# A change to a kernel

A Trainium2 kernel in raw Bass. Each change is traced through the code before it is run; then its result is given, and at the end why.

## The inputs

From the reference program:

~~~python
D_MODEL = 1024
BATCH = 1
SEQ = 512
DEPTH = 1
DEC_BATCH = 1
DEC_SEQ = 512
PAST_LEN = 128
GRID_W = 64
EPS = 1e-6
SSD_HEAD_DIM = 64
D_INNER = D_MODEL // 2
SSD_HEADS = D_INNER // SSD_HEAD_DIM
SSD_GROUPS = 2
SSD_STATE = 64
SSD_CHUNK = 128
CONV_W = 4
CONV_LEFT = (CONV_W - 1) // 2
CONV_CH = D_INNER + 2 * SSD_GROUPS * SSD_STATE
DT_MIN = 0.001
DT_MAX = 0.1
NA_HEADS = 4
NA_HEAD_DIM = D_MODEL // 16
NA_WIDTH = NA_HEADS * NA_HEAD_DIM
NA_MAX_KH = 8
NA_KW = 16
POOL_WINDOWS = (2, 4, 8, 16)
POOL_GROUPS = 4
POOL_WIDTH = D_MODEL - D_INNER - NA_WIDTH
POOL_GROUP_DIM = POOL_WIDTH // POOL_GROUPS
D_MIX = D_INNER + NA_WIDTH + POOL_WIDTH
D_IN = D_INNER + CONV_CH + 2 * SSD_HEADS + 3 * NA_WIDTH + POOL_WIDTH
SPLIT_POINTS = (D_INNER, D_INNER + CONV_CH, D_INNER + CONV_CH + 2 * SSD_HEADS, D_INNER + CONV_CH + 2 * SSD_HEADS + NA_WIDTH, D_INNER + CONV_CH + 2 * SSD_HEADS + 2 * NA_WIDTH, D_INNER + CONV_CH + 2 * SSD_HEADS + 3 * NA_WIDTH)
N_MEM = 256
~~~

The reference program's inputs, by name, type and shape:

~~~text
x_prompt: float32 [1, 512, 1024]
x_sample: float32 [1, 512, 1024]
mem_prompt: float32 [1, 256, 1024]
mem_sample: float32 [1, 256, 1024]
norm_mix: float32 [1, 1024]
w_in: float32 [1, 1024, 2320]
conv_w: float32 [1, 4, 768]
conv_b: float32 [1, 768]
dt_bias: float32 [1, 2, 8]
a_log: float32 [1, 2, 8]
d_skip: float32 [1, 8]
ssd_norm: float32 [1, 512]
na_q_norm: float32 [1, 64]
na_k_norm: float32 [1, 64]
na_rpb: float32 [1, 4, 15, 31]
pool_w: float32 [1, 4, 64, 64]
pool_scale: float32 [1, 256]
w_out: float32 [1, 1024, 1024]
norm_xa: float32 [1, 1024]
norm_mem: float32 [1, 1024]
w_xq: float32 [1, 1024, 512]
w_xkv: float32 [1, 1024, 1024]
xq_norm: float32 [1, 128]
xk_norm: float32 [1, 128]
w_xo: float32 [1, 512, 1024]
norm_ffn: float32 [1, 1024]
w_router_group: float32 [1, 1024, 4]
b_router_group: float32 [1, 4]
w_router_expert: float32 [1, 1024, 32]
b_router_expert: float32 [1, 32]
w_e_gate: float32 [1, 32, 1024, 256]
w_e_up: float32 [1, 32, 1024, 256]
w_e_down: float32 [1, 32, 256, 1024]
~~~

## The kernel

This version passes the check below. Parts that the changes do not touch are left out, as marked.

~~~python
from contextlib import ExitStack
import concourse.bass as bass
import numpy as np
from concourse import mybir
F32 = mybir.dt.float32
F32R = mybir.dt.float32r
F16 = mybir.dt.float16
BF16 = mybir.dt.bfloat16
I32 = mybir.dt.int32
U32 = mybir.dt.uint32
ALU = mybir.AluOpType
ACT = mybir.ActivationFunctionType
AX_X = mybir.AxisListType.X
P = 128
D = 1024
KT = D // P
SEQS = 2
T = 512
TPS = T // P
NT = SEQS * TPS
EPS = 1e-6
NEG = -1e30
SSD_H, SSD_P, SSD_G, SSD_N = 8, 64, 2, 64
D_INNER = SSD_H * SSD_P
CONV_W = 4
GRID_W, ROWS = 64, 8
NA_H, NA_D, NA_KW = 4, 64, 16
RPB_R, RPB_C = 15, 31
POOL_D = 64
# ... lines 30 to 33 left out
DE = 256
NO = (2 * NT * P - 1) // P
# ... lines 36 to 45 stand in the diff
ROUND = 2.0 ** 23
def timeline():
    tl = []
    def mixed(main, *others):
        for group in spread(main, *others):
            tl.extend(group)
    def spread(main, *others):
        n, out = len(main), []
        for i, step in enumerate(main):
            out.append(list(step if isinstance(step, list) else [step]))
            for o in others:
                for x in o[len(o) * i // n:len(o) * (i + 1) // n]:
                    out[-1] += x if isinstance(x, list) else [x]
        return out
    def quarters(u):
        return [("w", u, q) for q in range(4)]
    for s in range(SEQS):
        t0 = s * TPS
# ... lines 64 to 89 stand in the diff
    tl += [("xld", i) for i in range(TPS, NT)]
    for i in range(TPS):
# ... lines 92 to 133 stand in the diff
    for i in tiles:
        out.append([("hn1", st, i)] + ([("hn3", st, i - 1)] if i > tiles[0] else []) + [("hn2", st, i)])
    return out + [[("hn3", st, tiles[-1])]]
def ssd_groups(s):
    dec, y, out = ([(kind, s, c) for c in range(TPS)] for kind in ("sdec", "sy", "sout"))
    back = [[("sback", s, 1), dec[0]]]
    return back + [[y[0]], [dec[1], out[0]], [y[1]], [dec[2], out[1]], [y[2]], [dec[3], out[2]], [y[3]], [out[3]]]
# ... lines 141 to 172 left out
class Plan:
    def __init__(self):
        self.tl = timeline()
        self.place = {}
        self.nth = {}
        seen = {}
        for step in self.tl:
# ... lines 180 to 186 left out
        self.free_no, count = {}, [0] * N_BANKS
# ... lines 188 to 192 left out
        self.raws = []
        for step in self.tl:
            if step[0] == "w":
                self.raws.append(step)
            elif step[0] == "norm" and step[1] in ("mix", "mem"):
                self.raws.append(step)
# ... lines 199 to 205 stand in the diff
        self.hs_no = {x: i for i, x in enumerate(self.hs)}
    def own_release(self, step, j):
        kind = step[0]
        if kind == "hT" and step[1] != "ffn":
# ... lines 210 to 232 left out
    def ht_last(self, use):
        st, i = use[1], use[2]
        return {"mix": ("z", "z", i), "mem": ("mv", "mv", i), "out": ("out", "out", i, 1), "xa": ("hn1", "xq", i)}[st]
def encoder_layer(nc, dram, out):
    plan = Plan()
    TL = plan.tl
    ctx = ExitStack()
    with ctx:
        def sem(name):
            return ctx.enter_context(nc.semaphore(name))
# ... lines 243 to 251 left out
        z_dram = nc.dram_tensor("gate_scratch", (NT, P, D_INNER), F32).ap()
        hn_dram = nc.dram_tensor("ffn_rows", (NT * P, D), F32).ap()
        px_dram = nc.dram_tensor("partial_rows", (NT * P, D), F32).ap()
        stk = ExitStack()
        ctx.enter_context(stk)
        at = {}
        def sb(name, shape, dt=F32):
            t = stk.enter_context(nc.sbuf_tensor(name, shape, dt))
            at[name] = nc.sbuf_base - int(np.prod(shape[1:])) * 4
            return t
        x_sb = sb("x_sb", [P, NT, D])
        ident = sb("ident", [P, P])
# ... lines 264 to 283 left out
        cT = carve(T)
        btm = carve(TPS, P)
# ... lines 286 to 292 stand in the diff
        gain = sb("gain", [P, D])
        ssq = sb("ssq", [P, 64])
        ms = sb("ms", [P, 64])
        rs = sb("rs", [P, 64])
# ... lines 297 to 310 left out
        tri_in = y2[:, 0:2 * P].rearrange("p (a b) -> p a b", a=2)
        mask = y2[:, 2 * P:2 * P + 32]
# ... lines 313 to 315 left out
        cols = sb("cols", [P, 40])
        cw, cb = cols[:, 0:24].rearrange("p (m j) -> p m j", m=6), cols[:, 24:30]
        p_scale, ssd_g, g_na, g_xa = cols[:, 30:32], cols[:, 32:36], cols[:, 36:38], cols[:, 38:40]
        rows = sb("rows", [P, 40])
# ... lines 320 to 325 left out
        bias_in = sm("bias_in", [P, 2, 2, ROWS, 32])
        bias_ed = sm("bias_ed", [P, 2, 2, ROWS, 16])
# ... lines 328 to 333 left out
        pw_sb = sm("pw_sb", [P, 2, POOL_D])
        p_inv = sm("p_inv", [P, 2, 17])
# ... lines 336 to 348 left out
        dec = sm("dec", [P, 2, SSD_H, P])
# ... lines 350 to 366 left out
        xn_ffn = sb("xn_ffn", [P, D])
        gain_ffn = sb("gain_ffn", [P, D])
# ... lines 369 to 387 left out
        assert nc.sbuf_base <= LIMIT
        stk.close()
# ... lines 390 to 396 stand in the diff
        g_place = ("Wh0", "Wl0", "hTh", "hTl")
        egr = [se(f"egr{i}", [P, 2, KT, DE], b) for i, b in enumerate(g_place)]
        egl = [se(f"egl{i}", [P, 2, KT, DE], b, 0, F32R) for i, b in enumerate(g_place)]
        edr = [se(f"edr{i}", [P, 2, D], "xkT", 2 * K4 * i) for i in range(3)]
# ... lines 401 to 455 left out
        vals_done = sem("vals_done")
        vals_full = sem("vals_full")
# ... lines 458 to 464 stand in the diff
        dhi_done = sem("dhi_done")
        glo_done = sem("glo_done")
# ... lines 467 to 494 left out
        def further(eng, body, first=None):
            eng.wait_ge(count_done, 1)
            count = eng.value_load(ovi[0:1, NO:NO + 1], min_val=0, max_val=NO)
            with eng.If(count > 0):
                if first is not None:
                    first()
                with eng.Fori(0, NO) as b:
                    with eng.If(b < count):
# ... lines 503 to 509 stand in the diff
        rs_done = sem("rs_done")
        xn_done = sem("xn_done")
        high = sem("high")
        low = sem("low")
        x_ld = [sem(f"x_ld{s}") for s in range(SEQS)]
        x1 = sem("x1")
        x2 = sem("x2")
        hsq = sem("hsq")
# ... lines 518 to 535 stand in the diff
        nao_st = [sem(f"nao_st{s}") for s in range(SEQS)]
        po_st = [sem(f"po_st{s}") for s in range(SEQS)]
# ... lines 538 to 557 left out
        hn_st = sem("hn_st")
        named = {"low": low, "x1": x1, "x2": x2, "hnorm": hnorm, "o_low": o_low, "conv_sum": conv_sum, "zg_done": zg_done}
        def pb(step, j=0):
            return bank[plan.place[step, j] % N_BANKS]
        def wait_full(eng, step, j=0):
            n = plan.place[step, j]
            eng.wait_ge(full[n % N_BANKS], n // N_BANKS + 1)
        def wait_released(eng, step, j=0):
            own = plan.own_release(step, j)
            if own:
                eng.wait_ge(named[own[0]], own[1])
            else:
                n = plan.place[step, j]
                eng.wait_ge(free[n % N_BANKS], plan.free_no[step, j])
        def take(pe, step, j=0):
            n = plan.place[step, j]
            if n >= N_BANKS:
                wait_released(pe, *plan.use_at[n - N_BANKS])
            return bank[n % N_BANKS]
        def is_full(step, j=0):
            return full[plan.place[step, j] % N_BANKS]
# ... lines 579 to 588 stand in the diff
        def unit_w(u):
            return Wh[u % 2], Wl[u % 2]
        def nth(*step):
            return plan.nth[step]
# ... lines 593 to 640 left out
        def col_range(u):
            if u < 10:
                return {U_QK: ("w_in", OFF_Q, 512), U_V: ("w_in", OFF_V, 256), U_XS: ("w_in", OFF_XBC, 512),
                        U_Z: ("w_in", OFF_Z, 512)}[u % 5]
            return {U_MK: ("w_xkv", 0, 512), U_MV: ("w_xkv", 512, 512), U_OUT0: ("w_out", 0, 512),
                    U_OUT1: ("w_out", 512, 512), U_XQ: ("w_xq", 0, 512)}[u]
# ... lines 647 to 660 stand in the diff
                    if i == 0:
                        wait_released(sp, ("nav", 1, 3))
                        wait_released(sp, ("convT", 1, 3))
                    elif i == TPS:
                        sp.wait_ge(ssd_st[SEQS - 1], 16 * TPS)
# ... lines 666 to 676 stand in the diff
                        w = dram["w_in"][0][2 * q * P:(2 * q + 2) * P, :].rearrange("(k p) n -> p k n", p=P)
                        v = slot[:, :].rearrange("p (k n) -> p k n", k=2)
                        c = OFF_XBC + D_INNER
                        sp.dma_start(v[:, :, 0:256], w[:, :, c:c + 256]).then_inc(done, 16)
                        sp.dma_start(v[:, :, 256:512], w[:, :, OFF_U:OFF_U + 256]).then_inc(done, 16)
                    elif u < 10 and u % 5 == U_V:
                        w = dram["w_in"][0][2 * q * P:(2 * q + 2) * P, :].rearrange("(k p) n -> p k n", p=P)
                        v = slot[:, :].rearrange("p (k n) -> p k n", k=2)
                        sp.dma_start(v[:, :, 0:256], w[:, :, OFF_V:OFF_V + 256]).then_inc(done, 16)
                        sp.dma_start(v[:, :, 256:272], w[:, :, OFF_DT:OFF_DT + 16]).then_inc(done, 16)
# ... lines 687 to 690 left out
                    else:
                        name, c0, n = col_range(u)
                        for a in range(2):
                            k = 2 * q + a
                            sp.dma_start(slot[:, a * 512:(a + 1) * 512],
                                         dram[name][0][k * P:(k + 1) * P, c0:c0 + n]).then_inc(done, 16)
                else:
                    i = step[2]
                    if step[0] == "mixT":
                        if i % TPS == 0:
                            sp.wait_ge(ssd_st[i // TPS], 16 * TPS)
                            sp.wait_ge(nao_st[i // TPS], 16 * 2)
                            sp.wait_ge(po_st[i // TPS], 16 * 2)
                        src = mix_dram[i].rearrange("p k t -> p (k t)")
                    elif step[0] == "norm" and step[1] == "mem":
# ... lines 706 to 713 stand in the diff
                to = to[:, j, :, :] if j < 2 else to[:, :, :]
                sp.dma_start(to, w.rearrange("(p k) n -> p k n", p=P)).then_inc(done, 16)
            def load_in(n):
                if n > 3:
                    sp.wait_ge(g_used, n - 3)
                for j in range(2):
                    load_piece(expert(n), egr[n % 4], j, eg_ld[n % 4][j])
            def load_down(n):
                if n == 0:
                    wait_full(sp, ("xs1", NT - 1), 1)
                    wait_released(sp, ("xs1", NT - 1), 1)
                elif n == 1:
                    wait_full(sp, ("xav", NT - 1))
# ... lines 727 to 748 left out
            def more(b):
                e = sp.value_load(ovi[0:1, bass.ds(b, 1)], min_val=0, max_val=NE - 1)
                sp.wait_ge(d_used, b + NE)
# ... lines 752 to 755 left out
        def _(pe):
            def three(dst, ah, al, bh, bl, first, last):
                pe.matmul(dst, ah, bh, start=first, stop=False)
                pe.matmul(dst, ah, bl, start=False, stop=False)
                return pe.matmul(dst, al, bh, start=False, stop=last)
            def wait_ht(st, i):
# ... lines 762 to 789 stand in the diff
                    pe.wait_ge(const_ld, 16 * N_CONST)
                    pe.wait_ge(init, N_INIT)
                    pe.wait_ge(init_p, 2)
                if kind == "hT":
                    st, i = step[1], step[2]
                    pe.wait_ge(xn_done, 1 + nth("norm", st, i))
                    for half in range(2):
# ... lines 797 to 803 stand in the diff
                    tokens_by_weights(step, step[1], step[2])
                elif kind in ("z", "mv"):
# ... lines 806 to 980 left out
                elif kind == "out":
# ... lines 982 to 991 stand in the diff
                elif kind == "xs1":
                    i = step[1]
                    s = i // TPS
                    wait_released(pe, ("hn3", "xq", i))
                    if i == 0:
                        wait_released(pe, ("hn3", "mk", 3))
# ... lines 998 to 1151 left out
        def _(act):
            chain = [0]
            def link(ins):
# ... lines 1155 to 1182 stand in the diff
                if n > 1:
                    act.wait_ge(g_used, n - 1)
# ... lines 1185 to 1187 left out
            for step in TL:
                kind = step[0]
                if kind == "init":
                    act.wait_ge(const_ld, 16 * N_CONST)
# ... lines 1192 to 1194 left out
                elif kind == "w":
# ... lines 1196 to 1201 left out
                    src, dst = raw_of(step), wh
# ... lines 1203 to 1205 left out
                    else:
                        copy(wh[:, q * 1024:(q + 1) * 1024], src[:, :]).then_inc(w_high, 1)
# ... lines 1208 to 1230 stand in the diff
                        wait_full(act, step, half)
                        if i and half == 0:
                            wait_full(act, ("router", i - 1))
# ... lines 1234 to 1292 left out
                elif kind == "convT":
                    s, m = step[1], step[2]
                    if m <= 4:
# ... lines 1296 to 1302 left out
                        dst = xs[:, :, m * P:(m + 1) * P] if m < 4 else btm[:, :, :]
# ... lines 1304 to 1346 left out
                elif kind in ("na1", "xs1"):
# ... lines 1348 to 1352 left out
                    for j in range(4):
                        src = pb(step, j // 2)[:, (j % 2) * 256:(j % 2) * 256 + 256] if kind == "xs1" else prob[:, j, 0:w]
                        ins = act.activation(prob[:, j, 0:w], src, ACT.Exp, bias=nmx[:, j:j + 1],
                                             accum_out=psm[:, j:j + 1])
# ... lines 1357 to 1434 left out
        def _(dve):
            chain = [0]
            def link(ins):
                chain[0] += 1
# ... lines 1439 to 1447 stand in the diff
                ts(g_xa[:, 0:1], g_xa[:, 0:1], XA_D ** -0.5, None, ALU.mult).then_inc(init, 1)
                ts(cwh[:, :, :], cw[:, :, :], 0.5, None, ALU.mult).then_inc(init, 1)
                ts(cbh[:, :], cb[:, :], 0.5, None, ALU.mult).then_inc(init, 1)
                tt(bias_in[:, :, :, :, :].rearrange("p a b r c -> p (a b r) c"),
                   bias_in[:, :, :, :, :].rearrange("p a b r c -> p (a b r) c"),
                   mask.unsqueeze(1).to_broadcast([P, 4 * ROWS, 32]), ALU.add).then_inc(init, 1)
                dve.wait_ge(init_a, 1)
                ts(a_row[:, :], a_row[:, :], -1.0, None, ALU.mult).then_inc(init, 1)
                dve.wait_ge(init, N_INIT)
# ... lines 1457 to 1459 left out
            def heads(v, h):
# ... lines 1461 to 1473 left out
            for step in TL:
# ... lines 1475 to 1480 left out
                elif kind == "w":
# ... lines 1482 to 1484 left out
                    cols = slice(q * 1024, (q + 1) * 1024)
# ... lines 1486 to 1488 left out
                    tt(lo, src, h, ALU.subtract).then_inc(w_low, 1)
                elif kind == "norm":
# ... lines 1491 to 1501 stand in the diff
                    for half in range(2):
                        dve.wait_ge(high, 2 * k + half + 1)
                        src = pb(step, half)[:, :] if kind == "hT" else raw_of(step)[:, half * 512:half * 512 + 512]
                        f = slice(4 * half, 4 * half + 4)
                        tt(hTl[:, f, c], src.rearrange("p (a b) -> p a b", a=4), hTh[:, f, c].bitcast(F32),
                           ALU.subtract).then_inc(low, 1)
                elif kind == "hn1":
# ... lines 1509 to 1513 left out
                    dve.tensor_reduce(hss[:, 0:g], heads(sqb[:, :], g), AX_X, ALU.add).then_inc(hsum, 1)
# ... lines 1515 to 1525 left out
                elif kind == "hn3":
                    st, i = step[1], step[2]
# ... lines 1528 to 1530 left out
                    if st == "qk":
                        for pair in range(2):
# ... lines 1533 to 1536 left out
                            for side in range(2):
                                at = 384 + 64 * side + 8 * r0
# ... lines 1539 to 1549 left out
                elif kind == "conv":
# ... lines 1551 to 1558 left out
                    for j, sh in ((0, -1), (2, 1), (3, 2)):
                        to = slice(max(0, -sh), T - max(0, sh))
# ... lines 1561 to 1566 left out
                    dst = cacc[:, k % 2, :] if m < 4 else (bT if m == 4 else cT)[:, :]
                    stt(dst, cth[:, :], 1.0, cacc[:, k % 2, :], ALU.add, ALU.mult).then_inc(conv_out, 1)
                elif kind == "z":
# ... lines 1570 to 1576 stand in the diff
                    for j in range(2):
                        r = slice(64 * j, 64 * j + 64)
# ... lines 1579 to 1581 left out
                elif kind == "dtv":
                    k = nth(*step)
                    s = step[1]
                    wait_released(dve, ("dtt", s))
                    by_tile = lambda v: v[:, :].unsqueeze(1).to_broadcast([P, TPS, 16])
                    link(tt(dt1[:, :, :], dtr[:, :, :], by_tile(dt_bias), ALU.add))
                    stt(dt2[:, :, :], dt1[:, :, :], -1.0, dt1[:, :, :], ALU.mult, ALU.max).then_inc(dt_v, 1)
# ... lines 1589 to 1609 left out
                elif kind in ("sback", "sy"):
# ... lines 1611 to 1634 left out
                    new = S_f[:, :] if kind == "sy" else S_b[:, c - 1, :]
# ... lines 1636 to 1694 left out
                elif kind == "na1":
# ... lines 1696 to 1699 left out
                    for par in range(2):
                        wait_full(dve, step, par)
                        for pair in range(2):
                            dst = prob[:, 2 * par + pair, 0:w]
                            src = pb(step, par)[:, pair * w:(pair + 1) * w]
                            if m < 3:
                                dst, src = (x.rearrange("p (b r c) -> p b r c", b=2, r=ROWS) for x in (dst, src))
# ... lines 1707 to 1731 left out
                elif kind == "nav":
# ... lines 1733 to 1737 left out
                    to = nao[:, :, :].rearrange("p a (r c) -> p a r c", r=ROWS)
# ... lines 1739 to 1970 left out
        def _(pool):
# ... lines 1972 to 1981 left out
            def heads(v, h=SSD_H):
# ... lines 1983 to 1989 left out
            for step in TL:
                kind = step[0]
                if kind == "init":
                    pool.wait_ge(init, N_INIT)
                elif kind == "norm":
                    k = nth(*step)
                    pool.wait_ge(sq_done, k + 1)
                    rsqrt(rs[:, k:k + 1], ms[:, k:k + 1], ssq[:, k:k + 1], 1.0 / D, EPS).then_inc(rs_done, 1)
                elif kind == "gain":
                    name = {"mem": "norm_mem", "xa": "norm_xa", "ffn": "norm_ffn"}[step[1]]
# ... lines 2000 to 2006 stand in the diff
                        pool.iota(iota_e[:, :], [[1, NE]], base=0, channel_multiplier=0,
                                  allow_small_or_imprecise_dtypes=True).then_inc(r_pool, 1)
# ... lines 2009 to 2020 left out
                elif kind == "hT" and step[1] == "ffn":
                    i = step[2]
                    pool.wait_ge(xn_done, 1 + nth("norm", "ffn", i))
                    pool.dma_start(hn_dram[i * P:(i + 1) * P, :], xn_ffn[:, :]).then_inc(hn_st, 16)
# ... lines 2025 to 2030 left out
                    rsqrt(hrs[:, k % 2, 0:g], hms[:, 0:g], hss[:, 0:g], 1.0 / n, EPS).then_inc(hrms, 1)
# ... lines 2032 to 2038 stand in the diff
                    wait_released(pool, step)
# ... lines 2040 to 2065 left out
                elif kind == "convT" and step[2] == 3:
# ... lines 2067 to 2070 left out
                    decayed(pool, s, 1, TPS - 1, per_head, heads)
                elif kind == "sback" and step[2] > 1:
                    decayed(pool, step[1], 1, step[2] - 1, per_head, heads)
# ... lines 2074 to 2081 stand in the diff
                    for dr in range(2):
                        ins = pool.tensor_tensor(heads(xdt[:, dr, :]), heads(xs[:, c, :]),
                                                 per_head(dts[:, c, dr * 8:dr * 8 + 8], SSD_P), ALU.mult)
                    ins.then_inc(xdt_done, 1)
                    pool.dma_start(zg[:, :], z_dram[k]).then_inc(z_ld, 16)
# ... lines 2087 to 2117 left out
            def gather_sums(n):
# ... lines 2119 to 2121 left out
                fetch(pg[n % 4][:, :], px_dram, idh[:, e:e + 1], last_row).then_inc(pg_ld[n % 4], 16)
            def store_rows(n):
                e = expert(n)
                pool.wait_ge(ey_done, n + 1)
                spread_rows(px_dram, idh[:, e:e + 1], pg[n % 4][:, :], last_row).then_inc(px_st[n % 4], 16)
# ... lines 2127 to 2132 left out
                spread_rows(out[1][0], ids[:, e:e + 1], pg[n % 4][:, :], last_half).then_inc(out_st, 16)
            pool.wait_ge(ids_done, 1)
# ... lines 2135 to 2141 stand in the diff
            gather_rows(3)
            for n in range(1, NE):
# ... lines 2144 to 2173 left out
def constants():
    tri = np.triu(np.ones((P, P), np.float32))
    inv = np.zeros((P, 2, 17), np.float32)
    for m in range(2):
        for j in range(2):
            w = 2 << (2 * m + j)
            t = np.concatenate([np.arange(8), np.arange(T - 8, T)])
            count = np.minimum(t + w // 2, T) - np.maximum(t - w // 2, 0)
            inv[64 * j:64 * j + 64, m, 0] = 1.0 / w
            inv[64 * j:64 * j + 64, m, 1:] = 1.0 / count
    key, qc = np.arange(2 * NA_KW)[None, :], (np.arange(P) % NA_KW)[:, None]
    mask = np.where((key >= qc) & (key < qc + NA_KW), 0.0, NEG).astype(np.float32)
    return {"c_mask": mask, "c_ident": np.eye(P, dtype=np.float32), "c_tri": np.stack([tri, tri.T]), "c_inv": inv}
def layouts(inputs):
# ... lines 2188 to 2190 left out
    conv = i["conv_w"].reshape(CONV_W, 6, P).transpose(2, 1, 0).reshape(P, 24)
    cols = [conv, by_p(i["conv_b"]), by_p(i["pool_scale"]), by_p(i["ssd_norm"]), twice(i["na_q_norm"]),
# ... lines 2193 to 2195 left out
    heads = i["na_rpb"].reshape(2, 2, RPB_R, RPB_C).transpose(1, 0, 2, 3)
# ... lines 2197 to 2199 left out
    rows = [i["dt_bias"].ravel(), i["a_log"].ravel(), i["d_skip"]]
# ... lines 2201 to 2206 left out
def kernel(**inputs):
# ... lines 2208 to 2210 left out
    arrays, dram = {}, {}
# ... lines 2212 to 2215 left out
    for name, a in arrays.items():
        dram[name] = nc.dram_tensor(name, a.shape, mybir.dt.from_np(a.dtype), kind="ExternalInput").ap()
# ... lines 2218 to 2223 left out
~~~

## The check

Each version is built for the chip and then run in the instruction-level simulator with its race detector on. The run must end, and the outputs must be finite and agree with the reference within bounds. A version can fail by a data race, a semaphore race, a deadlock, NaN or inf, wrong values, a read of memory that it has not written, or a refusal by the build. The simulator fills memory that was never written with NaN and refuses most reads of bytes that still belong to an earlier tile.

## Change 1, to the kernel above

~~~diff
--- before.py
+++ after.py
@@ -36,10 +36,9 @@
 NL = 8 + NE
 U_QK, U_V, U_BCU, U_XS, U_Z = range(5)
 U_MK, U_MV, U_OUT0, U_OUT1, U_XQ, U_XO = range(10, 16)
-N_RAW = 2
+N_PLACES = 8
 LIMIT = 229344
 N_BANKS = 8
-N_FIRST = 2
 N_CONST = 8
 N_INIT = 8
 N_RPOOL = 5
@@ -64,26 +63,32 @@
         u0 = 5 * s
         tiles = range(t0, t0 + TPS)
         if s == 0:
-            for i in tiles:
-                tl += [("norm", "mix", i), ("w", U_QK, i), ("hT", "mix", i)] + ([("init",)] if i == 0 else [])
-        dtv = [[("dtp", s)], [("vc", s, 0)], [("dtt", s), ("vt", s, 0), ("vc", s, 1)], [("vt", s, 1)]]
-        main = spread(lagged("qk", tiles), quarters(u0 + U_V)) + spread(dtv, quarters(u0 + U_BCU))
-        mixed(main, ssd_groups(s - 1) if s else [])
+            tl += [("norm", "mix", 0), ("w", U_QK, 0), ("norm", "mix", 1), ("w", U_QK, 1), ("hT", "mix", 0),
+                   ("norm", "mix", 2), ("w", U_QK, 2), ("norm", "mix", 3), ("w", U_QK, 3)]
+            tl += [("hT", "mix", i) for i in range(1, TPS)]
+        heads = spread(lagged("qk", tiles), quarters(u0 + U_V))
+        if s == 0:
+            heads[0].append(("init",))
+        last = heads.pop()
+        dtv = [[("dtp", s)] + last, [("vc", s, 0)], [("dtt", s), ("vt", s, 0), ("vc", s, 1)], [("vt", s, 1)]]
+        main = heads + spread(dtv, quarters(u0 + U_BCU))
+        mixed(main, ssd_groups(s - 1)[:-1] if s else [])
         conv, conv_t, u, u_t, na1, na2, nav = ([(kind, s, m) for m in range(n)] for kind, n in (
             ("conv", 6), ("convT", 5), ("u", 2), ("uT", 2), ("na1", 4), ("na2", 4), ("nav", 4)))
-        mixed([[conv[4]], [u[0], na1[0]], [conv_t[4], conv[5]], [na2[0], u_t[0], u[1], nav[0]]],
-              quarters(u0 + U_XS))
-        mixed([[na1[1], conv[0]], [conv[1], conv_t[0], na2[1]]], quarters(u0 + U_Z))
-        tl += [u_t[1], conv[2], nav[1], conv_t[1], na1[2], conv[3], conv_t[2]]
         st, nxt = ("mix", range(t0 + TPS, t0 + 2 * TPS)) if s == 0 else ("mem", range(4))
         z, norm, h_t = [("z", "z", i) for i in tiles], [("norm", st, i) for i in nxt], [("hT", st, i) for i in nxt]
-        mixed([[norm[0], z[0], na2[2]], [h_t[0], norm[1], z[1], nav[2], na1[3], ("dtv", s)],
-               [h_t[1], norm[2], z[2], ("dt", s), conv_t[3], na2[3]], [h_t[2], norm[3], z[3], ("sback", s, 3), nav[3]]],
+        mixed([[u[0]], [conv[4], na1[0]], [conv[5], conv_t[4]] + (ssd_groups(s - 1)[-1] if s else []),
+               [na2[0], u_t[0], u[1], nav[0]]], quarters(u0 + U_XS))
+        mixed([[na1[1], conv[0]], [conv[1], conv_t[0], na2[1]]], quarters(u0 + U_Z))
+        tl += [u_t[1], ("dtv", s), norm[0], conv[2], nav[1], conv_t[1], na1[2], norm[1], conv[3], conv_t[2]]
+        mixed([[z[0], h_t[0], na2[2]], [z[1], h_t[1], norm[2], nav[2], na1[3]],
+               [z[2], h_t[2], ("dt", s), conv_t[3], norm[3], na2[3]], [z[3], ("sback", s, 3), nav[3], h_t[3]]],
               quarters(u0 + 5 if s == 0 else U_MK))
-        tl += [h_t[3], ("sback", s, 2), ("gain", "xa" if s else "mem")]
+        tl += [("sback", s, 2), ("gain", "xa" if s else "mem")]
     main = spread(lagged("mk", range(4)), quarters(U_MV))
+    last = main.pop()
     mv, mix_t = [("mv", "mv", i) for i in range(4)], [("mixT", "out", i) for i in range(NT)]
-    main += spread([[mv[0]], [mv[1], mix_t[0]], [mv[2], mix_t[1]], [mv[3], mix_t[2]]], quarters(U_OUT0),
+    main += spread([[mv[0]] + last, [mv[1], mix_t[0]], [mv[2], mix_t[1]], [mv[3], mix_t[2]]], quarters(U_OUT0),
                    [("xld", i) for i in range(TPS)])
     main += spread([[("out", "out", i, 0)] + ([mix_t[3]] if i == 0 else []) for i in range(TPS)], quarters(U_OUT1))
     mixed(main, ssd_groups(1))
@@ -92,42 +97,33 @@
         tl += [("out", "out", i, 1), mix_t[TPS + i]]
     tl += [("out", "out", i, 0) for i in range(TPS, NT)]
     mixed([[("out", "out", TPS, 1), ("norm", "xa", 0)], [("out", "out", TPS + 1, 1), ("hT", "xa", 0), ("norm", "xa", 1)],
-           ("out", "out", TPS + 2, 1), [("out", "out", TPS + 3, 1), ("hT", "xa", 1)]], quarters(U_XQ))
-    tl += [("gain", "ffn")]
-    for i in range(-2, NT + 2):
+           ("out", "out", TPS + 2, 1)], quarters(U_XQ))
+    xo = quarters(U_XO)
+    tl += [("gain", "ffn"), ("hn1", "xq", 0), ("hn2", "xq", 0), ("out", "out", TPS + 3, 1), ("hT", "xa", 1),
+           ("norm", "xa", 2), ("hn3", "xq", 0), xo[0], xo[1], ("hn1", "xq", 1), ("hn2", "xq", 1), ("xs1", 0),
+           ("xsn", 0), xo[2], xo[3]]
+    for i in range(NT + 2):
         def on(j, *steps):
             return list(steps) if 0 <= j < NT else []
-        if i >= 1:
-            tl += on(i + 2, ("norm", "xa", i + 2))
-        tl += on(i, ("xs2", i))
-        if i >= 0:
-            tl += on(i + 2, ("hT", "xa", i + 2))
-        tl += on(i + 1, ("hn3", "xq", i + 1))
-        tl += on(i, ("xav", i))
-        tl += on(i + 1, ("xs1", i + 1))
         routed = on(i - 2, ("topk", i - 2))
         ranked = on(i - 2, ("rank", i - 2), ("slots", i - 2))
+        tl += on(i, ("xs2", i)) + on(i + 2, ("hT", "xa", i + 2)) + on(i + 1, ("hn3", "xq", i + 1))
+        tl += on(i, ("xav", i)) + on(i + 1, ("xs1", i + 1))
         if i < NT:
-            tl += routed
-        tl += on(i + 1, ("xsn", i + 1))
-        tl += on(i + 2, ("hn1", "xq", i + 2), ("hn2", "xq", i + 2))
-        if i < NT - 1:
-            tl += ranked
-        if i == -1:
-            tl.append(("norm", "xa", 2))
-        if i < 0:
-            tl += quarters(U_XO)[2 * i + 4:2 * i + 6]
-        tl += on(i - 1, ("norm", "ffn", i - 1))
-        if i == NT:
-            tl += routed
-        if NT - 1 <= i <= NT:
-            tl.append(("pre", i - NT + 1))
-        tl += on(i, ("xo", i))
-        tl += on(i - 1, ("hT", "ffn", i - 1), ("router", i - 1))
-        if i > NT:
-            tl += routed
-        if i >= NT - 1:
-            tl += ranked
+            tl += routed + on(i - 1, ("norm", "ffn", i - 1)) + on(i + 1, ("xsn", i + 1))
+            tl += on(i + 2, ("hn1", "xq", i + 2), ("hn2", "xq", i + 2))
+            if i < NT - 1:
+                tl += ranked
+            else:
+                tl.append(("pre", 0))
+            tl += on(i - 1, ("hT", "ffn", i - 1)) + [("xo", i)] + on(i + 3, ("norm", "xa", i + 3))
+            tl += on(i - 1, ("router", i - 1))
+            if i == NT - 1:
+                tl += ranked
+        elif i == NT:
+            tl += [("norm", "ffn", i - 1)] + routed + [("pre", 1), ("hT", "ffn", i - 1), ("router", i - 1)] + ranked
+        else:
+            tl += routed + ranked
     return tl + [("place",)]
 def lagged(st, tiles):
     out = []
@@ -199,7 +195,23 @@
             elif step[0] == "mixT":
                 self.raws.append(step)
         self.loads = [x for x in self.tl if x[0] == "xld" or x in self.raws]
-        self.raw_no = {r: i for i, r in enumerate(self.raws)}
+        at = {x: k for k, x in enumerate(self.tl)}
+        def freed(x):
+            return at["hT", x[1], x[2]] if x[0] == "norm" else at[x]
+        self.raw_at, self.raw_before, self.last_in = {}, {}, {}
+        landed = [0] * N_PLACES
+        for x in self.raws:
+            late = x[0] == "w" and x[1] >= U_XQ
+            if x[:2] == ("norm", "mix") and x[2] < TPS:
+                p = 4 + x[2]
+            else:
+                p = min((0, 1, 3) if late else (0, 1, 2),
+                        key=lambda q: freed(self.last_in[q]) if q in self.last_in else -1)
+            self.raw_before[x] = self.last_in.get(p)
+            assert p not in self.last_in or freed(self.last_in[p]) < at[x]
+            self.last_in[p] = x
+            landed[p] += 16 if x[0] == "norm" else 32
+            self.raw_at[x] = p, landed[p]
         self.ht = [x for x in self.tl if (x[0] == "hT" and x[1] != "ffn") or x[0] == "mixT"]
         self.ht_no = {x: i for i, x in enumerate(self.ht)}
         self.hs = [x for x in self.tl if x[0] == "hT" or x[0] == "mixT"]
@@ -286,7 +298,7 @@
         zg = carve(D_INNER)
         Wh = [sb(f"Wh{i}", [P, 4096], F32R) for i in range(2)]
         Wl = [sb(f"Wl{i}", [P, 4096], F32R) for i in range(2)]
-        raw = [sb(f"raw{i}", [P, 1024]) for i in range(N_RAW)]
+        raw = [sb(f"raw{i}", [P, 1024]) for i in range(2)]
         hTh = sb("hTh", [P, KT, T], F32R)
         hTl = sb("hTl", [P, KT, T], F32R)
         xn = sb("xn", [P, D])
@@ -390,7 +402,9 @@
         oneh_p = nc.alloc_sbuf_tensor_at("oneh_p", [P, 2 * NT, P], BF16, offset=at["raw0"])
         idv = nc.alloc_sbuf_tensor_at("idv", [P, 2, NT, 2, NE], BF16, offset=at["y1"])
         oh = nc.alloc_sbuf_tensor_at("oh", [P, 2, NT, NE], F32, offset=at["y1"] + 2048)
-        NORMED = {"mix": (xn, gain), "mem": (xn, gain), "xa": (xn, gain), "ffn": (xn_ffn, gain_ffn)}
+        squares = dec[:, 0, :, :].rearrange("p h l -> p (h l)")
+        places = [t[:, :] for t in (raw[0], raw[1], xn, xn_ffn)] + [x_sb[:, TPS + i, :] for i in range(TPS)]
+        GAIN = {"mix": gain, "mem": gain, "xa": gain, "ffn": gain_ffn}
         def se(name, shape, base, off=0, dt=F32):
             return nc.alloc_sbuf_tensor_at(name, shape, dt, offset=at[base] + off)
         K4 = 4096
@@ -458,7 +472,7 @@
         meta_done = sem("meta_done")
         halves_done = sem("halves_done")
         count_done = sem("count_done")
-        x_st = [sem(f"x_st{i}") for i in range(NT)]
+        x_st = [sem(f"x_st{i}") for i in range(TPS)]
         eg_ld = [[sem(f"eg_ld{i}{a}") for a in range(2)] for i in range(4)]
         ed_ld = [sem(f"ed_ld{i}") for i in range(3)]
         ghi_done = sem("ghi_done")
@@ -503,7 +517,7 @@
                         body(b)
         full = [sem(f"bank_full{b}") for b in range(N_BANKS)]
         free = [sem(f"bank_free{b}") for b in range(N_BANKS)]
-        raw_full = [sem(f"raw_full{i}") for i in range(N_RAW)]
+        raw_full = [sem(f"raw_full{i}") for i in range(N_PLACES)]
         w_high = sem("w_high")
         w_low = sem("w_low")
         sq_done = sem("sq_done")
@@ -518,18 +532,18 @@
         hsum = sem("hsum")
         hrms = sem("hrms")
         hnorm = sem("hnorm")
-        first_ld = sem("first_ld")
+        ident_ld = sem("ident_ld")
         const_ld = sem("const_ld")
         init = sem("init")
         init_p = sem("init_p")
         init_a = sem("init_a")
-        gain_ld = {st: sem(f"gain_ld_{st}") for st in ("mem", "xa", "ffn")}
+        gain_ld = {st: sem(f"gain_ld_{st}") for st in ("mix", "mem", "xa", "ffn")}
         conv_sum = sem("conv_sum")
         conv_th = sem("conv_th")
         conv_out = sem("conv_out")
         zt_done = sem("zt_done")
         zg_done = sem("zg_done")
-        z_st = [sem(f"z_st{i}") for i in range(NT)]
+        z_st = [sem(f"z_st{i}") for i in range(TPS)]
         z_ld = sem("z_ld")
         u_win = sem("u_win")
         ssd_st = [sem(f"ssd_st{s}") for s in range(SEQS)]
@@ -579,10 +593,19 @@
         def is_free(step, j=0):
             return free[plan.place[step, j] % N_BANKS]
         def raw_of(step):
-            return raw[plan.raw_no[step] % N_RAW]
+            return places[plan.raw_at[step][0]]
         def wait_raw(eng, step):
-            r = plan.raw_no[step]
-            eng.wait_ge(raw_full[r % N_RAW], 32 * (r // N_RAW + 1))
+            p, count = plan.raw_at[step]
+            eng.wait_ge(raw_full[p], count)
+        def wait_raw_used(eng, step):
+            if step[0] == "w":
+                eng.wait_ge(w_low, 1 + nth(*step))
+            elif step[0] == "norm":
+                wait_full(eng, ("hT",) + step[1:], 1)
+            else:
+                eng.wait_ge(low, 2 * plan.ht_no[step] + 2)
+        def normed(st, i):
+            return {"xa": xn[:, :], "ffn": xn_ffn[:, :]}[st] if st in ("xa", "ffn") else raw_of(("norm", st, i))
         def ht_cols(step):
             i = plan.ht_no[step] % TPS
             return slice(i * P, (i + 1) * P)
@@ -647,14 +670,15 @@
         block = ctx.enter_context(nc.Block())
         @block.sync
         def _(sp):
-            def released_raw(r):
-                step = plan.raws[r]
-                if step[0] == "w":
-                    sp.wait_ge(w_low, 1 + nth(*step))
-                elif step[0] == "norm":
-                    sp.wait_ge(xn_done, 1 + nth(*step))
-                else:
-                    sp.wait_ge(low, 2 * plan.ht_no[step] + 2)
+            def row(ap, count, offset=0):
+                return bass.AP(ap.tensor, offset, [[0, P], [1, count]])
+            def load_constants():
+                for dst, src in ((tri_in, dram["c_tri"].rearrange("a p n -> p a n")), (cols[:, :], dram["l_cols"]),
+                                 (rows[:, :], row(dram["l_rows"], 40)), (mask, dram["c_mask"]),
+                                 (bias_in[:, :, :, :, :], dram["l_bias_in"]), (bias_ed[:, :, :, :, :], dram["l_bias_ed"]),
+                                 (pw_sb[:, :, :], dram["pool_w"][0].rearrange("(m g) c d -> (g c) m d", g=2)),
+                                 (p_inv[:, :, :], dram["c_inv"])):
+                    sp.dma_start(dst, src).then_inc(const_ld, 16)
             for step in plan.loads:
                 if step[0] == "xld":
                     i = step[1]
@@ -666,11 +690,9 @@
                     sp.dma_start(x_sb[:, i, :], dram["x"][i // TPS][0][(i % TPS) * P:(i % TPS + 1) * P, :])\
                         .then_inc(x_ld[i // TPS], 16)
                     continue
-                r = plan.raw_no[step]
-                slot = raw[r % N_RAW]
-                if r >= N_RAW:
-                    released_raw(r - N_RAW)
-                done = raw_full[r % N_RAW]
+                slot, done = raw_of(step), raw_full[plan.raw_at[step][0]]
+                if plan.raw_before[step]:
+                    wait_raw_used(sp, plan.raw_before[step])
                 if step[0] == "w":
                     u, q = step[1], step[2]
                     if u < 10 and u % 5 == U_BCU:
@@ -706,8 +728,15 @@
                         src = dram["mem"][i // 2][0][(i % 2) * P:(i % 2 + 1) * P, :]
                     else:
                         src = dram["x"][i // TPS][0][(i % TPS) * P:(i % TPS + 1) * P, :]
-                    for a in range(2):
-                        sp.dma_start(slot[:, a * 512:(a + 1) * 512], src[:, a * 512:(a + 1) * 512]).then_inc(done, 16)
+                    if step[0] == "norm":
+                        sp.dma_start(slot, src).then_inc(done, 16)
+                    else:
+                        for a in range(2):
+                            sp.dma_start(slot[:, a * 512:(a + 1) * 512], src[:, a * 512:(a + 1) * 512]).then_inc(done, 16)
+                if step == ("norm", "mix", 0):
+                    sp.dma_start(gain[:, :], row(dram["norm_mix"], D)).then_inc(gain_ld["mix"], 16)
+                elif step == ("w", U_QK, 3):
+                    load_constants()
             def load_piece(e, to, j, done):
                 w = dram[("w_e_gate", "w_e_up", "w_e_down")[j]][0]
                 w = w[e] if isinstance(e, int) else w[bass.ds(e, 1)].rearrange("o d n -> (o d) n")
@@ -762,28 +791,39 @@
                 step = ("mixT", st, i) if st == "out" else ("hT", st, i)
                 pe.wait_ge(low, 2 * plan.ht_no[step] + 2)
                 return ht_cols(step)
+            landed = set()
             def wait_unit(u):
+                landed.add(u)
                 pe.wait_ge(w_low, 1 + nth("w", u, 3))
+            def by_quarter(u):
+                new = u not in landed
+                landed.add(u)
+                def wait_quarter(k):
+                    if new and k % 2 == 0:
+                        pe.wait_ge(w_low, 1 + nth("w", u, k // 2))
+                return wait_quarter
             def tokens_by_weights(step, st, i, n=512):
                 c = wait_ht(HT_STAGE[st], i)
                 u = unit_for(st, i)
-                wait_unit(u)
+                wait_quarter = by_quarter(u)
                 wh, wl = unit_w(u)
                 b = take(pe, step)
                 for k in range(KT):
+                    wait_quarter(k)
                     last = three(b[:, 0:n], hTh[:, k, c], hTl[:, k, c], wh[:, k * 512:k * 512 + n],
                                  wl[:, k * 512:k * 512 + n], k == 0, k == KT - 1)
                 last.then_inc(is_full(step), 1)
             def channels_by_tokens(step, s, u, c0, m=P):
                 wait_ht("mix", s * TPS + TPS - 1)
-                wait_unit(u)
+                wait_quarter = by_quarter(u)
                 wh, wl = unit_w(u)
                 b = take(pe, step)
                 for k in range(KT):
+                    wait_quarter(k)
                     w = slice(k * 512 + c0, k * 512 + c0 + m)
                     last = three(b[0:m, :], wh[:, w], wl[:, w], hTh[:, k, :], hTl[:, k, :], k == 0, k == KT - 1)
                 last.then_inc(is_full(step), 1)
-            pe.wait_ge(first_ld, 16 * N_FIRST)
+            pe.wait_ge(ident_ld, 16)
             for step in TL:
                 kind = step[0]
                 if kind == "init":
@@ -797,7 +837,7 @@
                         b = take(pe, step, half)
                         for j in range(4):
                             f = 4 * half + j
-                            last = pe.transpose(b[:, j * P:(j + 1) * P], NORMED[st][0][:, f * P:(f + 1) * P],
+                            last = pe.transpose(b[:, j * P:(j + 1) * P], normed(st, i)[:, f * P:(f + 1) * P],
                                                 ident[:, :])
                         last.then_inc(is_full(step, half), 1)
                 elif kind == "hn1":
@@ -982,10 +1022,11 @@
                     i, half = step[2:]
                     c = wait_ht("out", i)
                     u = U_OUT0 + half
-                    wait_unit(u)
+                    wait_quarter = by_quarter(u)
                     wh, wl = unit_w(u)
                     b = take(pe, step)
                     for k in range(KT):
+                        wait_quarter(k)
                         w = slice(k * 512, (k + 1) * 512)
                         last = three(b[:, :], hTh[:, k, c], hTl[:, k, c], wh[:, w], wl[:, w], k == 0, k == KT - 1)
                     last.then_inc(is_full(step), 1)
@@ -1155,28 +1196,12 @@
                 chain[0] += 1
                 ins.then_inc(a_chain, 1)
                 act.wait_ge(a_chain, chain[0])
-            n = [0]
-            def load(dst, src):
-                act.dma_start(dst, src).then_inc(first_ld if n[0] < N_FIRST else const_ld, 16)
-                n[0] += 1
-            def row(ap, count, offset=0):
-                return bass.AP(ap.tensor, offset, [[0, P], [1, count]])
-            load(ident[:, :], dram["c_ident"])
-            load(gain[:, :], row(dram["norm_mix"], D))
-            load(tri_in, dram["c_tri"].rearrange("a p n -> p a n"))
-            load(cols[:, :], dram["l_cols"])
-            load(rows[:, :], row(dram["l_rows"], 40))
-            load(pw_sb[:, :, :], dram["pool_w"][0].rearrange("(m g) c d -> (g c) m d", g=2))
-            load(p_inv[:, :, :], dram["c_inv"])
-            load(bias_in[:, :, :, :, :], dram["l_bias_in"])
-            load(bias_ed[:, :, :, :, :], dram["l_bias_ed"])
-            load(mask, dram["c_mask"])
-            assert n[0] == N_FIRST + N_CONST
+            act.dma_start(ident[:, :], dram["c_ident"]).then_inc(ident_ld, 16)
             def copy(dst, src, **kw):
                 return act.activation(dst, src, ACT.Copy, **kw)
             def stored(i):
                 for j in range(i, i + 4):
-                    act.wait_ge(x_st[j], 16)
+                    act.wait_ge(x_st[j % TPS], 16 * (j // TPS + 1))
                 act.wait_ge(xn_done, 1 + nth("norm", "ffn", i + 3))
             def gate_high(n, a):
                 act.wait_ge(eg_ld[n % 4][a], 16 * (n // 4 + 1))
@@ -1208,23 +1233,32 @@
                 elif kind == "norm":
                     st, i = step[1], step[2]
                     k = nth(*step)
-                    if k and not (st == "ffn" and i == 0):
-                        wait_full(act, [x for x in transposed if (x[1] == "ffn") == (st == "ffn")
-                                        and TL.index(x) < TL.index(step)][-1], 1)
-                    if st == "ffn" and i:
-                        act.wait_ge(hn_st, 16 * i)
+                    before_it = [x for x in transposed if x[1] == st and TL.index(x) < TL.index(step)]
                     if st in ("mix", "mem"):
+                        if k:
+                            act.wait_ge(sq_done, k)
+                        if st == "mem":
+                            wait_full(act, ("sy", 0, TPS - 1), 0)
                         wait_raw(act, step)
-                        src = raw_of(step)[:, :]
+                        src, dst = raw_of(step), squares
                     else:
+                        dst = normed(st, i)
+                        if before_it:
+                            wait_full(act, before_it[-1], 1)
+                        else:
+                            wait_raw_used(act, plan.last_in[2 if st == "xa" else 3])
                         if st == "xa":
                             act.wait_ge(x1, 1 + max(nth("out", "out", i, half) for half in range(2)))
                         else:
+                            if i:
+                                act.wait_ge(hn_st, 16 * i)
                             act.wait_ge(x2, 2 * i + 2)
                         src = x_sb[:, i, :]
-                    act.activation(NORMED[st][0][:, :], src, ACT.Square, accum_out=ssq[:, k:k + 1]).then_inc(sq_done, 1)
+                    act.activation(dst, src, ACT.Square, accum_out=ssq[:, k:k + 1]).then_inc(sq_done, 1)
                     if st == "ffn":
-                        act.dma_start(px_dram[i * P:(i + 1) * P, :], x_sb[:, i, :]).then_inc(x_st[i], 16)
+                        if i >= TPS:
+                            act.wait_ge(x_st[i - TPS], 16)
+                        act.dma_start(px_dram[i * P:(i + 1) * P, :], x_sb[:, i, :]).then_inc(x_st[i % TPS], 16)
                 elif kind == "hT" and step[1] == "ffn":
                     i = step[2]
                     for half in range(2):
@@ -1439,9 +1473,9 @@
                 ins.then_inc(s_chain, 1)
                 dve.wait_ge(s_chain, chain[0])
             tt, ts, stt = dve.tensor_tensor, dve.tensor_scalar, dve.scalar_tensor_tensor
-            dve.wait_ge(first_ld, 16 * N_FIRST)
             def derive_constants():
                 dve.wait_ge(const_ld, 16 * N_CONST)
+                dve.wait_ge(ident_ld, 16)
                 dve.tensor_copy(tri_r[:, :, :], tri_in).then_inc(init, 1)
                 ts(ones_r[:, :], ident[:, :], 0.0, 1.0, ALU.mult, ALU.add).then_inc(init, 1)
                 ts(g_na[:, 0:1], g_na[:, 0:1], NA_D ** -0.5, None, ALU.mult).then_inc(init, 1)
@@ -1491,11 +1525,9 @@
                     st, i = step[1], step[2]
                     k = nth(*step)
                     dve.wait_ge(rs_done, k + 1)
-                    if st != "mix":
-                        dve.wait_ge(gain_ld[st], 16)
-                    src = raw_of(step)[:, :] if st in ("mix", "mem") else x_sb[:, i, :]
-                    to, g = NORMED[st]
-                    stt(to[:, :], src, rs[:, k:k + 1], g[:, :], ALU.mult, ALU.mult).then_inc(xn_done, 1)
+                    dve.wait_ge(gain_ld[st], 16)
+                    src = raw_of(step) if st in ("mix", "mem") else x_sb[:, i, :]
+                    stt(normed(st, i), src, rs[:, k:k + 1], GAIN[st][:, :], ALU.mult, ALU.mult).then_inc(xn_done, 1)
                 elif kind == "mixT" or kind == "hT" and step[1] != "ffn":
                     k = plan.ht_no[step]
                     c = ht_cols(step)
@@ -1570,7 +1602,7 @@
                     k = nth(*step)
                     dve.wait_ge(zt_done, k + 1)
                     if k:
-                        dve.wait_ge(z_st[k - 1], 16)
+                        dve.wait_ge(z_st[(k - 1) % TPS], 16 * ((k - 1) // TPS + 1))
                     stt(zg[:, :], sqb[:, :], 1.0, pb(step)[:, :], ALU.add, ALU.mult).then_inc(zg_done, 1)
                 elif kind == "uT":
                     s, m = step[1], step[2]
@@ -2000,7 +2032,7 @@
                     pool.wait_ge(xn_done, before("norm", step))
                     if step[1] == "ffn":
                         wait_mixed(pool)
-                    pool.dma_start(NORMED[step[1]][1][:, :], bass.AP(dram[name].tensor, 0, [[0, P], [1, D]])).then_inc(gain_ld[step[1]], 16)
+                    pool.dma_start(GAIN[step[1]][:, :], bass.AP(dram[name].tensor, 0, [[0, P], [1, D]])).then_inc(gain_ld[step[1]], 16)
                     if step[1] == "ffn":
                         pool.memset(router_w[:, :, NG:8], 0.0)
                         pool.memset(router_b[:, NG:8], NEG).then_inc(r_pool, 1)
@@ -2032,7 +2064,7 @@
                 elif kind == "z":
                     k = nth(*step)
                     pool.wait_ge(zg_done, k + 1)
-                    pool.dma_start(z_dram[k], zg[:, :]).then_inc(z_st[k], 16)
+                    pool.dma_start(z_dram[k], zg[:, :]).then_inc(z_st[k % TPS], 16)
                 elif kind == "u":
                     s, m = step[1], step[2]
                     k = nth(*step)
@@ -2074,8 +2106,8 @@
                 elif kind == "sdec":
                     s, c = step[1], step[2]
                     k = nth(*step)
-                    pool.wait_ge(z_st[k], 16)
-                    pool.wait_ge(z_st[s * TPS + TPS - 1], 16)
+                    pool.wait_ge(z_st[c], 16 * (s + 1))
+                    pool.wait_ge(z_st[TPS - 1], 16 * (s + 1))
                     if k:
                         wait_full(pool, ("sy",) + chunks[k - 1], 0)
                         pool.wait_ge(y_done, k)
@@ -2135,7 +2167,7 @@
             gather_rows(0)
             gather_rows(1)
             for i in range(NT):
-                pool.wait_ge(x_st[i], 16)
+                pool.wait_ge(x_st[i % TPS], 16 * (i // TPS + 1))
             gather_rows(2)
             for n in range(4):
                 gather_sums(n)
~~~

### Trace

1. Hunks, in order.
   - Constants: `N_RAW` and `N_FIRST` go; `N_PLACES = 8` comes.
   - `timeline`: opening norms grouped, `init` moved into `heads[0]`, `heads.pop()` and `main.pop()` added, u/conv/z/norm/hT reordered, tail loop rewritten.
   - `Plan`: `raw_at`, `raw_before`, `last_in` replace `raw_no`.
   - SBUF: two `raw` tiles kept; `squares` over `dec[:, 0]`; `places` over raw, `xn`, `xn_ffn` and `x_sb[:, 4..7]`.
   - Semaphores: `x_st` and `z_st` shrink to four; `ident_ld` and `gain_ld["mix"]` are added.
   - SP: new waits before raw loads; constants loaded from SP.
   - PE: `by_quarter` replaces `wait_unit` in three places.
   - ACT: constant loads leave; Square gets new destinations and waits.
   - DVE: normalises in place; z waits re-indexed.
   - Pool: `z_st` and `x_st` re-indexed, `GAIN` used.

2. Raw places. Do counts match increments? A weight quarter or mixT adds 32 by two DMAs, and a norm adds 16 by one `sp.dma_start(slot, src)`. `landed[p] += 16 if x[0] == "norm" else 32` agrees on the printed branches.
   - Opening: norms 0..3 go to places 4..7; QK quarters 0, 1, 2 go to places 0, 1, 2, and quarter 3 returns to place 0 behind quarter 0.
   - Middle, s = 0: norm 4 and norm 5 hold two places, so the first z group's quarter uses the third. Norm 6 then takes the place freed by `h_t[0]`, which is earlier in the list. The `assert` holds there.
   - Reuse waits on `wait_full(hT, 1)`, which covers both halves because PE matmuls complete in order. A weight's `w_low` follows `w_high`, so both readers are done.

3. In-place norm: `stt(normed(st, i), src, ...)` waits `rs_done`, which follows `sq_done`, which follows `wait_raw`. PE transposes behind `xn_done`. The chain orders landing, square, normalise, transpose and reload.

4. `squares` over `dec`. Could it be still in use? The mix norms all precede the first `sdec` step. The mem norms wait `wait_full(act, ("sy", 0, TPS - 1), 0)`, and `if k: act.wait_ge(sq_done, k)` orders repeated Squares. The code that reads `dec` is left out, so this is only consistent with what is printed.

5. `z_st` with four entries. DMA 0 and DMA 4 share `z_st[0]`. DVE's k = 1 waits `z_st[0] >= 16`; DMA 4 waits `zg_done >= 5`, which is behind that. `sdec(0, c)` is on Pool before z 4, so its wait for 16 is past before DMA 4 is issued; `sdec(1, c)` waits 32. At k = 5 DVE waits `z_st[0] >= 32`. The first and second increments are therefore separated. `x_st` has `act.wait_ge(x_st[i - TPS], 16)` before each second DMA.

6. Initial loads. PE waits `ident_ld`; DVE waits it in `derive_constants`, and waits `gain_ld["mix"]` before the first normalise. Const DMAs still number eight, as `N_CONST` says: tri, cols, rows, mask, bias_in, bias_ed, pw, inv. Whether the `x_sb` rows overlap carved buffers is decided in left-out lines.

7. `by_quarter`: quarter q holds k = 2q and 2q+1, and `wait_quarter` waits at k = 0, 2, 4, 6 for `w_low >= 1 + nth("w", u, k // 2)`. Data is there before it is read. It does still need all four quarters before `last.then_inc(is_full(step), 1)`. Is the fourth quarter always earlier in the timeline than the first user?

8. `spread(lagged("qk", tiles), quarters(u0 + U_V))` by hand. `lagged` gives four groups plus a final `[hn3 qk 3]`, so n = 5. Slices `4*i//5 : 4*(i+1)//5` are empty, 0:1, 1:2, 2:3, 3:4. The last group is thus `[hn3 qk 3, w V 3]`: it carries the fourth quarter.
   `last = heads.pop()` takes that whole group, and `[("dtp", s)] + last` puts `dtp` in front of it. New order: dtp, hn3, w V 3. The dt columns are loaded with unit V (`v[:, :, 256:272]`), so `dtp` needs that quarter.

9. The same with mem: `spread(lagged("mk", range(4)), quarters(U_MV))` ends in `[hn3 mk 3, w MV 3]`; `last = main.pop()` and `[mv[0]] + last` give mv 0, hn3 mk 3, w MV 3. The old text appended mv 0 after the whole list.

10. Do the engines' orders let this through? PE at mv 0 runs k = 0..5, then at k = 6 waits for `w_low` of MV quarter 3. That increment is DVE's `tt(lo, src, h, ALU.subtract).then_inc(w_low, 1)` at step `w MV 3`, whose `lo` is the source minus the high copy that ACT makes at the same step with `.then_inc(w_high, 1)`. ACT and DVE both walk `for step in TL`.
    The mv bank must be emptied by ACT or DVE: the Trainium skill's PSUM page states that GpSimd and DMA cannot touch PSUM. A drain of mv 0 at its own step waits `full`, which PE raises only after k = 7, and it stands before `w MV 3` on that engine. If ACT drains, no `w_high`, hence no `w_low`; if DVE drains, no `w_low` directly. Either way PE, DVE and ACT form a cycle.

11. Could the drain be made at a later step instead? The dtp and mv drains on ACT and DVE are in left-out lines. The printed loops handle each result at its own kind (z reads `pb(step)` in its own branch, hT likewise). The dtp instance comes first, already in s = 0, and has the same shape: PE holds at k = 6 while the draining engine waits for `full` of dtp ahead of `w V 3`. Escape would need both drains postponed past the quarter.

12. Is `wait_quarter` perhaps skipped? `landed` does not hold V before dtp, nor MV before mv 0, so `new` is true. Restoring `wait_unit` semantics would wait for the same quarter, so the timing of the wait does not matter; the position of the quarter does.

13. Remaining: `gain ffn` now precedes `("out", "out", TPS + 3, 1)`; what `wait_mixed` waits for is left out. Unit XO's quarters follow out(7, 1), so slot 1 is free, and hT xa 1 reuses mixT 5's columns after out(5, 1).

14. Weighing: no race or wrong count was found in the printed places. The certain feature is a weight quarter listed behind its first consumer. With in-order engine loops that forecasts a standstill at dtp of the first sequence, independent of timing; the only doubt is the unseen drain.

Verdict before the run: it deadlocks (chance of passing: 8 in 100).

### Result

The version deadlocked.

~~~text
DeadlockException: Deadlock detected!
simulate(): machine quiescent with 41 timeline(s) still parked — deadlock:
  core 0 I-10914: parked on SemWait { wait: SyncWait { sync_type: semaphore, id: 180, ant_name: Some("bank_free6"), wait_mode: sem_ge_imm, wait_value: Some(2), wait_reg: None }, receive_overhead_ns: 35 }
  core 0 I-161: parked on SemWait { wait: SyncWait { sync_type: semaphore, id: 191, ant_name: Some("w_low"), wait_mode: sem_ge_imm, wait_value: Some(8), wait_reg: None }, receive_overhead_ns: 0 }
  core 0 I-6392: parked on SemWait { wait: SyncWait { sync_type: semaphore, id: 173, ant_name: Some("bank_full7"), wait_mode: sem_ge_imm, wait_value: Some(2), wait_reg: None }, receive_overhead_ns: 8 }
[cut]
~~~

## Trying a fix

Steps 8 to 12 found it. `w_low` at least 8 is V quarter 3, and `bank_full7` at least 2 is likely `dtp`'s own result; the printed message is cut. Popping before spreading lists every quarter ahead of `dtp` and `mv`, keeping both moved forward.

~~~diff
--- before.py
+++ after.py
@@ -67,8 +67,9 @@
                    ("norm", "mix", 2), ("w", U_QK, 2), ("norm", "mix", 3), ("w", U_QK, 3)]
             tl += [("hT", "mix", i) for i in range(1, TPS)]
-        heads = spread(lagged("qk", tiles), quarters(u0 + U_V))
+        heads = lagged("qk", tiles)
+        last = heads.pop()
+        heads = spread(heads, quarters(u0 + U_V))
         if s == 0:
             heads[0].append(("init",))
-        last = heads.pop()
         dtv = [[("dtp", s)] + last, [("vc", s, 0)], [("dtt", s), ("vt", s, 0), ("vc", s, 1)], [("vt", s, 1)]]
         main = heads + spread(dtv, quarters(u0 + U_BCU))
@@ -86,6 +87,7 @@
               quarters(u0 + 5 if s == 0 else U_MK))
         tl += [("sback", s, 2), ("gain", "xa" if s else "mem")]
-    main = spread(lagged("mk", range(4)), quarters(U_MV))
+    main = lagged("mk", range(4))
     last = main.pop()
+    main = spread(main, quarters(U_MV))
     mv, mix_t = [("mv", "mv", i) for i in range(4)], [("mixT", "out", i) for i in range(NT)]
     main += spread([[mv[0]] + last, [mv[1], mix_t[0]], [mv[2], mix_t[1]], [mv[3], mix_t[2]]], quarters(U_OUT0),
~~~

With four groups left, `spread` puts one quarter in each, so all four precede `dtp` or `mv` 0 on every engine. The group counts passed to `mixed` stay the same. Each quarter moves one group earlier; its weight slot's previous unit has been consumed by then, and its raw place satisfies the assert. The remaining risk is a second fault that the standstill hid, in the reuse of `dec` or the rewritten tail, whose consumers are partly left out. Chance of passing: 77 in 100.

The patched version passed the check.

The pass confirms that order in the timeline was the fault. The patch cures it: each V and MV quarter precedes the first `dtp` or `mv` that reads it, and no wait is added. The change stays whole, with `dtp` and `mv[0]` still ahead of the last `hn3`. The MV hunk was not tested alone, so its own need is not proven. That I-6392 waits for `dtp`'s result rests on left-out bank allocation. The printed messages name no engine: the wait for `w_low` at least 8 may be PE's, or SP's before it reloads the raw place of V quarter 3. Either shows that this quarter was never split. The patched version was not run on a chip.

## Why change 1 failed

The rule, from the code: PE, ACT and DVE each walk `TL` in order, so a weight quarter must be listed before the first drain of a result that needs it. The earlier kernel kept to this by appending `dtv`, and the `mv` groups, after the whole spread list. A chip would hang too: the Trainium skill's page on debugging hangs names an unsatisfiable set of semaphore waits as a usual cause (not run).

The trace in hindsight. The verdict was right. Steps 8 and 9 decided it, by following the last quarter into the popped group behind its first user. Recounted, the following hold: the slices empty, 0:1, 1:2, 2:3, 3:4; eight constant DMAs; `hT xa 1` with index 21 and `mixT` 5 with index 17, both column 1.

Step 10 says too much with "Either way PE, DVE and ACT form a cycle": if DVE drains, PE and DVE alone close it. Steps 10 and 11 rested on left-out drains, and step 11 also on the left-out PE branch of `dtp`; the deadlock and the pass of the patched version, which changes only the order, support them for `dtp`. The stall at `mv` 0 in step 10 was not reached before the patch removed it. The doubts in steps 4, 6 and 13 (readers of `dec`, the `x_sb` overlap, `wait_mixed`) are settled for the simulator only, by the same pass.

To carry over. When a schedule builder pops or regroups a list into which loads were already spread, compute the slices for the real lengths and check that each load still stands before the first step at which an in-order engine that prepares it waits for a result that needs it.
